# A change to a kernel

A Trainium2 kernel in Tile for eight cores. Each change is traced through the code before it is run; then its result is given, and at the end why.

## The inputs

From the reference program:

~~~python
D_MODEL = 1024
BATCH = 1
SEQ = 256
DEPTH = 2
GRID_W = 64
CTX_LEN = 256
RET_HEADS = 4
RET_DK = 128
RET_DV = 256
RET_CHUNK = 128
RET_GAMMA_EXP0 = 5
NA_HEADS = 8
NA_DH = 64
NA_KH_MAX = 8
NA_KW = 16
FOU_GROUPS = 4
FOU_DG = 128
N_BRANCH = 3
D_FF = 2816
ROPE_BASE = 10000.0
LN_EPS = 1e-6
RET_QK_W = RET_HEADS * RET_DK
RET_V_W = RET_HEADS * RET_DV
NA_W = NA_HEADS * NA_DH
FOU_W = FOU_GROUPS * FOU_DG
SPLIT_SIZES = (RET_QK_W, RET_QK_W, RET_V_W, RET_V_W, NA_W, NA_W, NA_W, FOU_W, N_BRANCH * D_MODEL)
SPLIT_POINTS = tuple(sum(SPLIT_SIZES[:i + 1]) for i in range(len(SPLIT_SIZES) - 1))
D_IN = sum(SPLIT_SIZES)
DEEPNORM_ALPHA = (2 * DEPTH) ** 0.25
DEEPNORM_BETA = (8 * DEPTH) ** -0.25
kernel_name = 'hybrid_retention_natten_fnet_prefix_trunk'
~~~

The reference program's inputs, by name, type and shape, before any split over the cores:

~~~text
x: bfloat16 [1, 256, 1024]
c: bfloat16 [1, 1024]
ctx: bfloat16 [1, 256, 1024]
c_ctx: bfloat16 [1024]
ada_w: bfloat16 [2, 1024, 9216]
ada_b: bfloat16 [2, 9216]
ln_w: bfloat16 [2, 3, 1024]
ln_b: bfloat16 [2, 3, 1024]
ffa_w1: bfloat16 [2, 1024, 2816]
ffa_w3: bfloat16 [2, 1024, 2816]
ffa_w2: bfloat16 [2, 2816, 1024]
mix_w_in: bfloat16 [2, 1024, 8192]
ret_decay_logit: bfloat16 [2, 2, 4]
ret_gn_w: bfloat16 [2, 1024]
ret_gn_b: bfloat16 [2, 1024]
ret_w_out: bfloat16 [2, 1024, 1024]
na_rpb: bfloat16 [2, 8, 15, 31]
na_w_out: bfloat16 [2, 512, 1024]
fou_w_out: bfloat16 [2, 512, 1024]
mix_w_o: bfloat16 [2, 1024, 1024]
ffb_w1: bfloat16 [2, 1024, 2816]
ffb_w3: bfloat16 [2, 1024, 2816]
ffb_w2: bfloat16 [2, 2816, 1024]
~~~

## The kernel

This version passes the check below. Parts that the changes do not touch are left out, as marked.

~~~python
import numpy as np
import ml_dtypes
from concourse import mybir
import concourse.bass as bass
bf = mybir.dt.bfloat16
f32 = mybir.dt.float32
i32 = mybir.dt.int32
ALU = mybir.AluOpType
ACTF = mybir.ActivationFunctionType
G = [list(range(8))]
C8 = ("core_a", "core_b", "hbm")
ALPHA = float(4 ** 0.25)
EPS = 1e-6
NBF = ml_dtypes.bfloat16
def input_shard_spec():
    return {
        "c": (None, C8),
        "c_ctx": (C8,),
        "ada_w": (None, C8, None),
        "ffa_w1": (None, None, C8),
        "ffa_w3": (None, None, C8),
        "ffa_w2": (None, C8, None),
# ... lines 23 to 34 left out
def _tables():
    p = np.arange(128)
    T = {}
# ... lines 38 to 53 left out
    ang = 2 * np.pi * np.outer(p, p) / 128.0
    sc = 1.0 / np.sqrt(256.0 * 128.0)
    cd = np.stack([np.cos(ang) * sc, -np.sin(ang) * sc], 1)
    T["dftd"] = cd.reshape(128, 2, 2, 64).transpose(0, 2, 1, 3).reshape(128, 2, 128)
    msk = np.full((128, 2, 256), -1e30)
    for qt in range(2):
        for pp in range(128):
            c = pp % 64
            st = min(max(c - 8, 0), 48)
            for i in range(4):
                msk[pp, qt, i * 64 + st : i * 64 + st + 16] = 0.0
    T["msk"] = msk
    m = (np.arange(2)[None, :] * 128 + p[:, None])[:, :, None]
    T["expo"] = n[None, None, :] - m
    order = ["ident", "rot", "cs", "dftn", "msk", "expo"]
    A = {"all": np.concatenate([T[k].reshape(128, -1) for k in order], 1), "dftd": T["dftd"]}
    return {k: np.ascontiguousarray(v.astype(NBF)) for k, v in A.items()}
NTB = 2816
def kernel(tc, ins, outs):
    nc = tc.nc
    V, S, PE, GP, SY = nc.vector, nc.scalar, nc.tensor, nc.gpsimd, nc.sync
    T = {k: nc.inline_tensor(v, name="tb_" + k) for k, v in _tables().items()}
    pid = SY.partition_id()
    from contextlib import ExitStack
    es = ExitStack()
    with es:
        cst = es.enter_context(tc.sbuf_pool(name="cst", bufs=1))
        wp = es.enter_context(tc.sbuf_pool(name="wp", bufs=2))
        ap = es.enter_context(tc.sbuf_pool(name="ap", bufs=2))
        sp = es.enter_context(tc.sbuf_pool(name="sp", bufs=2))
        pm = es.enter_context(tc.psum_pool(name="pm", bufs=4))
        py = es.enter_context(tc.psum_pool(name="py", bufs=2))
        pz = es.enter_context(tc.psum_pool(name="pz", bufs=1))
        class Driver:
            def __init__(self):
                self.gens, self.now, self.done = [], 0, set()
            def add(self, prio, gen):
                self.gens.append([prio, 0 if not self.gens else self.now, None, gen])
                self.gens.sort(key=lambda g: g[0])
            def run(self):
                while self.gens:
                    for g in self.gens:
                        if g[2] is not None and g[2] in self.done:
                            g[1], g[2] = max(g[1], self.now), None
                    free = [g for g in self.gens if g[2] is None]
                    ready = [g for g in free if g[1] <= self.now]
                    if not ready:
                        self.now = min(g[1] for g in free)
                        continue
                    g = ready[0]
                    try:
                        r = next(g[3])
                    except StopIteration:
                        self.gens.remove(g)
                        continue
                    if isinstance(r, str):
                        g[2] = r
                    else:
                        self.now += r[0]
                        g[1] = self.now + r[1]
        D = Driver()
        cnt = [0]
        def nm(s):
            cnt[0] += 1
            return f"{s}{cnt[0]}"
        def ptile(shape, dt=f32):
            return pm.tile(shape, dt, tag="mm", name=nm("mm"))
        def stile(shape, dt, tag, bufs=None):
            if bufs:
                return sp.tile(shape, dt, tag=tag, name=nm(tag), bufs=bufs)
            return sp.tile(shape, dt, tag=tag, name=nm(tag))
        cv = cst.tile([128, 2], bf, name="cv")
        S.dma_start(out=cv[:, 0:1], in_=ins["c"].rearrange("a p -> p a"))
        S.dma_start(out=cv[:, 1:2], in_=ins["c_ctx"].rearrange("(p a) -> p a", a=1))
        tb = cst.tile([128, NTB], bf, name="tb")
        ident = tb[:, 0:128]
        S.dma_start(out=ident, in_=T["all"][:, 0:128])
        pkb = cst.tile([72, 2, 128], bf, name="pkb")
        S.dma_start(out=pkb[:], in_=ins["ada_b"].rearrange("l (m p) -> m l p", p=128))
        DEPTH = 3
        chain = []
        def bulk(out, in_):
            i = SY.dma_start(out=out, in_=in_)
            if len(chain) >= DEPTH:
                tc.add_manual_dep(
                    i.ins,
                    chain[-DEPTH].ins.name,
                    mybir.DependencyInfo(mybir.DependencyClass.Sync, mybir.DependencyReason.DATA),
                    reason="bulk loads in turn",
                )
            chain.append(i)
        ada = {}
        def load_ada(l, q):
            t = wp.tile([128, 3072], bf, tag="ada", name=nm("ada"), bufs=2)
            for e in range(2):
                bulk(t[:, e * 1536 : e * 1536 + 1536], ins["ada_w"][l, :, 3072 * q + e * 1536 : 3072 * q + e * 1536 + 1536])
            ada[l, q] = t
        def load_ffn(w1, w3, w2, l):
            a = wp.tile([128, 8, 352], bf, tag="w1", name=nm("w1"), bufs=2)
            for e in range(2):
                bulk(a[:, 4 * e : 4 * e + 4], ins[w1][l, 512 * e : 512 * e + 512].rearrange("(k p) c -> p k c", p=128))
            b = wp.tile([128, 8, 352], bf, tag="w3", name=nm("w3"), bufs=2)
            for e in range(2):
                bulk(b[:, 4 * e : 4 * e + 4], ins[w3][l, 512 * e : 512 * e + 512].rearrange("(k p) c -> p k c", p=128))
            c = wp.tile([128, 3, 1024], bf, tag="w2", name=nm("w2"), bufs=2)
            for e in range(2):
                bulk(c[:, e, :], ins[w2][l, 128 * e : 128 * e + 128])
            bulk(c[0:96, 2, :], ins[w2][l, 256:352])
            return a, b, c
        NW = 1344
        O_RQ, O_RK, O_RG, O_G, O_NQ, O_V = 0, 128, 256, 384, 768, 896
        def load_mix(l):
            t = wp.tile([128, 8, NW], bf, tag="win", name=nm("win"), bufs=1)
            src = ins["mix_w_in"][l]
            hd = pid // 2
            def seg(o, off, w):
                bulk(t[:, :, o : o + w], src[:, bass.ds(off, w)].rearrange("(k p) c -> p k c", p=128))
# ... lines 171 to 181 left out
            wr = wp.tile([128, 8, 128], bf, tag="wr", name=nm("wr"))
            bulk(wr[:], ins["ret_w_out"][l].rearrange("(k p) c -> p k c", p=128))
            wn = wp.tile([128, 8, 128], bf, tag="wn", name=nm("wn"))
            bulk(wn[0:64], ins["na_w_out"][l].rearrange("(k p) c -> p k c", p=64))
            bulk(wn[64:128], ins["fou_w_out"][l].rearrange("(k p) c -> p k c", p=64))
            wo = wp.tile([128, 1024], bf, tag="wo", name=nm("wo"))
# ... lines 188 to 191 left out
        for st, nme in ((0, "x"), (1, "ctx")):
            t = ap.tile([128, 2, 1024], bf, tag=f"rv{st}", name=nm("xrow"), bufs=1)
            xrow.append(t)
        bulk(xrow[0][:], ins["x"][0].rearrange("(a p) d -> p a d", p=128))
        Wa0 = load_ffn("ffa_w1", "ffa_w3", "ffa_w2", 0)
        bulk(xrow[1][:], ins["ctx"][0].rearrange("(a p) d -> p a d", p=128))
        xo = cst.tile([64, 1024], bf, name="xo")
        for st, nme in ((0, "x"), (1, "ctx")):
            SY.dma_start(out=xo[32 * st : 32 * st + 32, :], in_=ins[nme][0, bass.ds(pid * 32, 32), :])
        load_ada(0, 1)
        pk = cst.tile([104, 128], bf, name="pk")
# ... lines 203 to 206 left out
        lg = cst.tile([1, 4], bf, name="lg")
        S.dma_start(out=lg[:], in_=ins["ret_decay_logit"].rearrange("l d h -> h (l d)"))
        bulk(tb[:, 128:NTB], T["all"][:, 128:NTB])
        dftd = cst.tile([128, 128], bf, name="dftd")
# ... lines 211 to 213 left out
        dftn = tb[:, 768:1792].rearrange("p (a b) -> p a b", a=2)
        msk = tb[:, 1792:2304].rearrange("p (a b) -> p a b", a=2)
        expo = tb[:, 2304:2816]
        onesb = cst.tile([128, 32], bf, name="onesb")
        V.memset(onesb[:], 1.0)
        mhalf = cst.tile([128, 2], f32, name="mhalf")
        V.memset(mhalf[:], -0.5)
        idf = cst.tile([128, 128], f32, name="idf")
        V.tensor_copy(idf[:], ident)
        one1 = cst.tile([1, 128], bf, name="one1")
        V.memset(one1[:], 1.0)
        onef = cst.tile([1, 32], f32, name="onef")
        V.memset(onef[:], 1.0)
        epsf = cst.tile([1, 2], f32, name="epsf")
        V.memset(epsf[:, 0:1], EPS)
        V.memset(epsf[:, 1:2], 0.0)
        cf = cst.tile([128, 2], f32, name="cf")
        S.activation(cf[:], cv[:], ACTF.Tanh, scale=0.5)
        cf2 = cst.tile([128, 2], f32, name="cf2")
        V.scalar_tensor_tensor(cf2[:], cf[:], 1.0, cv[:], ALU.add, ALU.mult)
        cb = cst.tile([128, 4], bf, name="cb")
        V.tensor_scalar(cb[:, 0:2], cf2[:], 0.5, None, ALU.mult)
        V.scalar_tensor_tensor(cb[:, 2:4], cf2[:], 0.5, cb[:, 0:2], ALU.mult, ALU.subtract)
        pkT = cst.tile([128, 104], f32, name="pkT")
        abT = cst.tile([128, 2, 72], f32, name="abT")
        def load_ab():
            pt2 = pm.tile([128, 2, 72], bf, tag="mm", name=nm("pl"))
            for l in range(2):
                PE.transpose(pt2[:, l, :], pkb[:, l, :], ident[0:72, 0:72])
            V.tensor_copy(abT[:], pt2[:])
        def load_params():
            pt = pm.tile([128, 104], bf, tag="mm", name=nm("pl"))
            PE.transpose(pt[:, 0:100], pk[0:100, :], ident[0:100, 0:100])
            V.tensor_copy(pkT[:, 0:100], pt[:, 0:100])
        def lnw(l, j):
            return pkT[:, (l * 3 + j) * 8 : (l * 3 + j) * 8 + 8]
        def lnb(l, j):
            return pkT[:, 48 + (l * 3 + j) * 8 : 48 + (l * 3 + j) * 8 + 8]
        mods = [cst.tile([128, 9, 8, 2], f32, name=f"mods{l}") for l in range(2)]
        def ada_part(l, j0, j1, mul=None):
            n = (j1 - j0) * 16
            ps = pm.tile([128, 24, 4], f32, tag="mm", name=nm("pl"))
            for b in range(j0 * 8, j1 * 8):
                PE.matmul(ps[:, b - j0 * 8, :], ada[l, j0 // 3][:, (b - j0 * 8) * 128 : (b - j0 * 8) * 128 + 128], cb[:], start=True, stop=True)
            yield 700, 300
            mp = stile([128, n], f32, "mp", 1)
            pc = stile([128, n // 2, 2], f32, "mc", 1)
            V.tensor_copy(pc[:], ps[:, :, 0:2])
            V.tensor_tensor(mp[:].rearrange("p (b v) -> p b v", v=2), pc[:], ps[:, :, 2:4], ALU.add)
            rc = stile([128, 8, n], f32, "mr", 1)
            with tc.collective(replica_groups=G, shared_outs=[rc[:]], sems=1, stream="m") as cc:
                (r,) = cc.sems
                inc = cc.remote_dma_broadcast_einops(rc[:], mp[:], remote_sem=r, repeat="R p f -> S p R f")
                cc.wait_inc(r, inc, acquire=[rc[:]])
            yield 0, 4000
            mv = mods[l][:, j0:j1].rearrange("p j t v -> p (j t) v")
            mv1 = mods[l][:, j0:j1].rearrange("p j t v -> p (j t v)")
            V.tensor_reduce(mv1, rc[:].rearrange("p r f -> p f r"), mybir.AxisListType.X, ALU.add)
            V.tensor_tensor(mv, mv, abT[:, l, j0 * 8 : j1 * 8].unsqueeze(2).to_broadcast([128, n // 2, 2]), ALU.add)
            for j in range(j0, j1):
                q = mods[l][:, j]
                if j % 3 == 1:
                    V.tensor_scalar(q, q, 1.0, None, ALU.add)
                elif j % 3 == 2:
                    V.tensor_scalar(q, q, 0.5 if j == 5 else 0.25, None, ALU.mult)
            D.done.add(f"mods{l}{j0 // 3}")
        def bc(v, w=32):
            return v.unsqueeze(2).to_broadcast([128, 8, w])
        def bcr(v, w=32):
            return v.unsqueeze(1).to_broadcast([128, 8, w])
        IS_D = 1.0 / 1024.0
        LNC = {}
        def prep_ln():
            w, b = pkT[:, 0:48], pkT[:, 48:96]
            C = cst.tile([128, 48, 8], bf, name="lnc")
            V.memset(C[:, :, 0], -IS_D)
            V.memset(C[:, :, 4], IS_D)
            V.tensor_scalar(C[:, :, 1], w, IS_D, None, ALU.mult)
            V.scalar_tensor_tensor(C[:, :, 2], w, 2 * IS_D, w, ALU.mult, ALU.mult)
            V.scalar_tensor_tensor(C[:, :, 3], w, 2 * IS_D, b, ALU.mult, ALU.mult)
            V.scalar_tensor_tensor(C[:, :, 5], w, IS_D, w, ALU.mult, ALU.mult)
            V.tensor_scalar(C[:, :, 6], b, IS_D, None, ALU.mult)
            V.scalar_tensor_tensor(C[:, :, 7], b, IS_D, b, ALU.mult, ALU.mult)
            ps = pm.tile([128, 384], f32, tag="mm", name=nm("pl"))
            PE.matmul(ps[0:32, :], onesb[:], C[:].rearrange("p a c -> p (a c)"), start=True, stop=True)
            Q = cst.tile([32, 6, 8], f32, name="lnq")
            V.tensor_reduce(Q[:], ps[0:32, :].rearrange("p (a t c) -> p a c t", a=6, t=8), mybir.AxisListType.X, ALU.add)
            K = cst.tile([32, 6, 6], f32, name="lnk")
            V.tensor_copy(K[:, :, 0], Q[:, :, 1])
            V.tensor_copy(K[:, :, 1], Q[:, :, 5])
            V.tensor_copy(K[:, :, 2], Q[:, :, 3])
            V.tensor_copy(K[:, :, 3], Q[:, :, 6])
            V.tensor_scalar(K[:, :, 4], Q[:, :, 6], 2.0, None, ALU.mult)
            sq = stile([32, 6], f32, "lsq", 1)
            V.tensor_tensor(sq[:], Q[:, :, 6], Q[:, :, 6], ALU.mult)
            V.scalar_tensor_tensor(K[:, :, 5], Q[:, :, 7], EPS, sq[:], ALU.add, ALU.subtract)
            for i in range(6):
                LNC[i // 3, i % 3] = (C[:, 8 * i : 8 * i + 8], K[:, i])
        cvT = cst.tile([128, 8, 2, 6], f32, name="cvT")
        cvB = cst.tile([128, 8, 2, 32], bf, name="cvB")
        V.memset(cvB[:], 0.0)
        CVS = {}
        def prep_cv(l, jn, nxt):
            c = cvT[:]
            bw = lnw(l, jn).unsqueeze(2).to_broadcast([128, 8, 2])
            bb = lnb(l, jn).unsqueeze(2).to_broadcast([128, 8, 2])
            if nxt is None:
                GP.memset(c[:, :, :, 0:4], 0.0)
                GP.tensor_copy(c[:, :, :, 4], bw)
                GP.tensor_copy(c[:, :, :, 5], bb)
            else:
                sc, sh = mods[nxt[0]][:, 3 * nxt[1] + 1], mods[nxt[0]][:, 3 * nxt[1]]
                GP.tensor_tensor(c[:, :, :, 0], sc, bw, ALU.mult)
                GP.tensor_tensor(c[:, :, :, 1], sc, bb, ALU.mult)
                GP.tensor_copy(c[:, :, :, 2], sc)
                GP.tensor_copy(c[:, :, :, 3], sh)
                GP.tensor_scalar(c[:, :, :, 4], bw, ALPHA, None, ALU.mult)
                GP.tensor_scalar(c[:, :, :, 5], bb, ALPHA, None, ALU.mult)
            V.tensor_copy(cvB[:, :, :, 0:6], c)
            V.tensor_tensor(cvB[:, :, :, 6:12], c, cvB[:, :, :, 0:6], ALU.subtract)
            V.tensor_copy(cvB[:, :, :, 12:18], cvB[:, :, :, 0:6])
            yield 0, 2000
            CV = wp.tile([64, 1024], bf, tag="cv", name=nm("cv"), bufs=2)
            pt = pm.tile([64, 1024], bf, tag="mm", name=nm("pl"))
            for t in range(8):
                PE.transpose(pt[:, t * 128 : t * 128 + 128], cvB[:, t].rearrange("p a b -> p (a b)"), ident)
            S.activation(CV[:], pt[:], ACTF.Copy)
            CVS[l, jn] = CV
            D.done.add(f"cv{l}{jn}")
            yield 500, 0
        def rowsum(z):
            zz = stile([128, 8, 2, 32], bf, "zz")
            V.tensor_copy(zz[:, :, 0, :], z)
            S.activation(zz[:, :, 1, :], z, ACTF.Square)
            return zz
        CF = []
        for st in range(2):
            t = cst.tile([32, 4, 6], f32, name=f"cf{st}")
            V.memset(t[:], 0.0)
            V.memset(t[:, 1, 3:4], 1.0)
            V.memset(t[:, 3, 5:6], 1.0)
            CF.append(t)
        CB = [cst.tile([32, 4, 18], bf, name=f"cb{st}") for st in range(2)]
        def gather_h(st, mine):
            h = ap.tile([128, 8, 8, 32], bf, tag=f"h{st}", name=nm("h"), bufs=1)
            with tc.collective(replica_groups=G, shared_outs=[h[:]], sems=1, stream=f"h{st}") as cc:
                (r,) = cc.sems
                inc = cc.remote_dma_broadcast_einops(h[:], mine[:], remote_sem=r, repeat="R p k n -> S p k R n")
                cc.wait_inc(r, inc, acquire=[h[:]])
            return h
        def first_norm(st):
            xr = xrow[st]
            bs = stile([128, 2, 2, 6], f32, "fbs", 1)
            mv = stile([128, 2, 2], f32, "fmv", 1)
            for a in range(2):
                for e in range(2):
                    V.bn_stats(bs[:, a, e], xr[:, a, e * 512 : e * 512 + 512])
                V.bn_aggr(mv[:, a], bs[:, a])
            ve = stile([128, 2], f32, "ve")
            V.tensor_scalar(ve[:], mv[:, :, 1], EPS, None, ALU.add)
            rr = stile([128, 2], f32, "gr")
            GP.tensor_tensor(rr[:], ve[:], mhalf[:], ALU.pow)
            nb = stile([128, 1], f32, "fnb")
            V.scalar_tensor_tensor(nb[:], mv[:, 1, 0:1], -1.0, rr[:, 1:2], ALU.mult, ALU.mult)
            xn = ap.tile([128, 2, 1024], bf, tag=f"src{st}", name=nm("xn"), bufs=1)
            S.activation(xn[:, 1], xr[:, 1], ACTF.Identity, scale=rr[:, 1:2], bias=nb[:])
            V.tensor_scalar(xn[:, 0], xr[:, 0], mv[:, 0, 0:1], rr[:, 0:1], ALU.subtract, ALU.mult)
            out = []
            for q in range(2):
                pt = ptile([128, 4, 256], bf)
                for t in range(4):
                    for a in range(2):
                        PE.transpose(pt[:, t, a * 128 : a * 128 + 128], xn[:, a, (4 * q + t) * 128 : (4 * q + t) * 128 + 128], ident)
                out.append(pt)
            return out
        def first_h(st, pts):
            h = ap.tile([128, 8, 8, 32], bf, tag=f"h{st}", name=nm("h"), bufs=1)
            for t in range(8):
                o = h[:, t].rearrange("p r n -> p (r n)")
                i = pts[t // 4][:, t % 4, :]
                a, b = mods[0][:, 1, t, st : st + 1], mods[0][:, 0, t, st : st + 1]
                if t % 2:
                    S.activation(o, i, ACTF.Identity, scale=a, bias=b)
                else:
                    V.tensor_scalar(o, i, a, b, ALU.mult, ALU.add)
            return h
        def resid0(st, s):
            u = stile([128, 256], f32, f"u{st}", 1)
            V.tensor_scalar(u[:].rearrange("p (a b) -> p a b", a=8), s, ALPHA, None, ALU.mult)
            ps = pz.tile([128, 256], f32, tag=f"z{st}", name=nm("pz"))
            PE.matmul(ps[:], idf[:], u[:], start=True, stop=False)
            return ps
        def rows_of(st, g, pt):
            o = 32 * st
            c, b = CF[st][:, g : g + 2], CB[st]
            V.tensor_copy(b[:, g : g + 2, 0:12].rearrange("p g (a c) -> p g a c", a=2), c.unsqueeze(2).to_broadcast([32, 2, 2, 6]))
            V.tensor_tensor(b[:, g : g + 2, 12:18], c, b[:, g : g + 2, 0:6], ALU.subtract)
            for e in range(2):
                PE.matmul(pt[o : o + 18, e * 32 : e * 32 + 32], b[:, g + e, :], ident[0:32, 0:32], start=True, stop=True)
            rc = stile([64, 64], bf, f"rc{st}{g}", 1)
            V.tensor_copy(rc[o : o + 18, :], pt[o : o + 18, 0:64])
            return rc[o : o + 18, :]
        def boundary(st, src, ps, l, jn, nxt):
            rv = ap.tile([128, 8, 8, 32], bf, tag=f"rv{st}", name=nm("rv"), bufs=1)
            with tc.collective(replica_groups=G, shared_outs=[rv[:]], sems=1, stream=f"r{st}") as cc:
                (r,) = cc.sems
                inc = cc.remote_dma_broadcast_einops(rv[:], src[:], remote_sem=r, rearrange="R p S k n -> S p R k n")
# ... lines 421 to 429 left out
            yield 900, 900
            yield f"cv{l}{jn}"
            C, K = LNC[l, jn]
            CV = CVS[l, jn][32 * st : 32 * st + 18]
            cf = CF[st]
            pt = pm.tile([128, 256], f32, tag="mm", name=nm("pl"))
# ... lines 436 to 440 left out
            yield 450, 0
            sm = stile([32, 6], f32, "st")
            V.tensor_copy(sm[:], pt[0:32, 0:6])
            v = stile([32, 1], f32, "vr")
            V.scalar_tensor_tensor(v[:], sm[:, 0:1], sm[:, 0:1], sm[:, 4:5], ALU.mult, ALU.subtract, reverse1=True)
            GP.tensor_tensor(cf[:, 2, 4:5], v[:], mhalf[0:32, 0:1], ALU.pow)
            r0 = cf[:, 2, 4:5]
            if nxt is not None:
                uaq = stile([32, 3], f32, "uaq")
                V.scalar_tensor_tensor(uaq[:], K[:, 0:3], sm[:, 0:1], sm[:, 1:4], ALU.mult, ALU.add)
                pp = stile([32, 4], f32, "ppq")
                V.scalar_tensor_tensor(pp[:, 0:1], uaq[:, 1:2], sm[:, 0:1], sm[:, 5:6], ALU.mult, ALU.add)
                V.scalar_tensor_tensor(pp[:, 2:3], uaq[:, 0:1], K[:, 4:5], uaq[:, 2:3], ALU.mult, ALU.subtract, reverse1=True)
                V.scalar_tensor_tensor(pp[:, 1:2], uaq[:, 0:1], uaq[:, 0:1], pp[:, 0:1], ALU.mult, ALU.subtract, reverse1=True)
                V.tensor_scalar(pp[:, 3:4], pp[:, 1:2], r0, pp[:, 2:3], ALU.mult, ALU.add)
                v2 = stile([32, 2], f32, "v2")
                V.tensor_scalar(v2[:, 0:1], pp[:, 3:4], r0, K[:, 5:6], ALU.mult, ALU.add)
                GP.tensor_tensor(cf[:, 1, 1:2], v2[:, 0:1], mhalf[0:32, 0:1], ALU.pow)
                V.scalar_tensor_tensor(v2[:, 1:2], uaq[:, 0:1], r0, K[:, 3:4], ALU.mult, ALU.add)
            V.tensor_tensor(cf[:, 3, 4:5], r0, sm[:, 0:1], ALU.mult)
            h = None
            if nxt is not None:
                r2 = cf[:, 1, 1:2]
                V.tensor_scalar(cf[:, 0:2, 0], cf[:, 2:4, 4], r2, None, ALU.mult)
                V.tensor_scalar(cf[:, 1, 2:3], v2[:, 1:2], r2, -1.0, ALU.mult, ALU.mult)
                yield 0, 4000
                rc = rows_of(st, 0, pm.tile([128, 64], f32, tag="mm", name=nm("pl")))
                yield 60, 350
                P = ptile([128, 8, 64])
                for t in range(8):
                    PE.matmul(P[:, t, :], CV[:, t * 128 : t * 128 + 128], rc, start=True, stop=True)
                a = stile([128, 8, 32], f32, "ma", 1)
                V.tensor_tensor(a[:], z, P[:, :, 0:32], ALU.mult)
                mine = ap.tile([128, 8, 32], bf, tag=f"mine{st}", name=nm("mine"))
                V.tensor_tensor(mine[:], a[:], P[:, :, 32:64], ALU.add)
                h = gather_h(st, mine)
                t_h = D.now + 4400
            else:
                yield 0, 1000
            rc = rows_of(st, 2, pm.tile([128, 64], f32, tag="mm", name=nm("pl")))
            yield 500, 350
            if nxt is None:
                P = ptile([128, 8, 64])
                for t in range(8):
                    PE.matmul(P[:, t, :], CV[:, t * 128 : t * 128 + 128], rc, start=True, stop=True)
                a = stile([128, 8, 32], f32, "ma", 1)
                V.tensor_tensor(a[:], z, P[:, :, 0:32], ALU.mult)
                yield 400, 1000
                fb = stile([128, 8, 32], bf, "fb", 1)
                V.tensor_tensor(fb[:], a[:], P[:, :, 32:64], ALU.add)
                return fb, None
            P = ptile([128, 8, 32])
            for t in range(8):
                PE.matmul(P[:, t, :], CV[:, t * 128 : t * 128 + 128], rc[:, 0:32], start=True, stop=True)
            u = stile([128, 256], f32, f"u{st}", 1)
            V.tensor_tensor(u[:].rearrange("p (a b) -> p a b", a=8), z, P[:], ALU.mult)
            yield 400, 1200
            ps = pz.tile([128, 256], f32, tag=f"z{st}", name=nm("pz"))
            PE.matmul(ps[:], idf[:], u[:], start=True, stop=False)
            for t in range(8):
                PE.matmul(ps[:, t * 32 : t * 32 + 32], CV[:, t * 128 : t * 128 + 128], rc[:, 32:64], start=False, stop=False)
            yield 700, max(0, t_h - D.now - 700)
            return ps, h
        evc = [0]
        def proj_out(st, lhs, rhs, nk, gate):
            src = ap.tile([128, 8, 8, 32], bf, tag=f"src{st}", name=nm("src"), bufs=1)
            for t2 in range(4):
                ps = py.tile([128, 2, 256], f32, tag="py", name=nm("py"))
                for q in range(2):
                    t = t2 * 2 + q
                    for k in range(nk):
                        PE.matmul(ps[:, q, :], lhs(k, t), rhs(k), start=(k == 0), stop=(k == nk - 1))
                for q in range(2):
                    t = t2 * 2 + q
                    o = src[:, :, t, :]
                    i = ps[:, q, :].rearrange("p (s n) -> p s n", s=8)
                    g = gate[:, t : t + 1]
                    if t % 4 != 3:
                        S.activation(o, i, ACTF.Copy, scale=g)
                    else:
                        V.tensor_scalar(o, i, g, None, ALU.mult)
                yield 2 * nk * 107, 0
            yield 0, 800
            return src
        def ffn(st, h, W, gate):
            w1, w3, w2 = W
            gt = stile([128, 3, 256], bf, f"g{st}", 1)
            for m in range(3):
                mw = 128 if m < 2 else 96
                ps = ptile([128, 2, 256])
                for wi, w in ((0, w1), (1, w3)):
                    for k in range(8):
                        PE.matmul(ps[0:mw, wi, :], w[:, k, m * 128 : m * 128 + mw], h[:, k].rearrange("p r n -> p (r n)"), start=(k == 0), stop=(k == 7))
                th = stile([128, 256], f32, "th", 2)
                S.activation(th[0:mw], ps[0:mw, 0, :], ACTF.Tanh, scale=0.5)
                u = stile([128, 256], f32, "u")
                V.scalar_tensor_tensor(u[0:mw], th[0:mw], 1.0, ps[0:mw, 0, :], ALU.add, ALU.mult)
                V.tensor_tensor(gt[0:mw, m, :], u[0:mw], ps[0:mw, 1, :], ALU.mult)
                yield 16 * 107, (1100 if m == 2 else 0)
            def kw(k):
                return 128 if k < 2 else 96
            return (yield from proj_out(
                st,
                lambda k, t: w2[0 : kw(k), k, t * 128 : t * 128 + 128],
                lambda k: gt[0 : kw(k), k, :],
                3,
                gate,
            ))
        DMX = [None, None]
        DMC = [None, None]
        BIAS = [None, None]
        def prep_masks():
            ps = pm.tile([128, 4], f32, tag="mm", name=nm("pl"))
            PE.matmul(ps[:], one1[:], lg[:], start=True, stop=True)
            lgv = cst.tile([128, 4], f32, name="lgv")
            V.tensor_copy(lgv[:], ps[:])
            ab = cst.tile([128, 4], f32, name="lab")
            S.activation(ab[:], lgv[:], ACTF.Abs)
            ex = cst.tile([128, 4], f32, name="lex")
            S.activation(ex[:], ab[:], ACTF.Exp, scale=-1.0)
            ln = cst.tile([128, 4], f32, name="lln")
            S.activation(ln[:], ex[:], ACTF.Ln, bias=1.0)
            gl = cst.tile([128, 4], f32, name="lgl")
            V.scalar_tensor_tensor(gl[:], lgv[:], 0.0, ln[:], ALU.min, ALU.subtract)
            lsc = cst.tile([128, 1], f32, name="lsc")
            V.memset(lsc[:], float(-0.5 * np.log(128.0)))
            for l in range(2):
                lf, lb = gl[:, 2 * l : 2 * l + 1], gl[:, 2 * l + 1 : 2 * l + 2]
                nb = cst.tile([128, 3], f32, name=f"nb{l}")
                V.tensor_scalar(nb[:, 0:1], lb, -1.0, None, ALU.mult)
                V.scalar_tensor_tensor(nb[:, 1:2], lf, 256.0, lsc[:], ALU.mult, ALU.add)
                V.scalar_tensor_tensor(nb[:, 2:3], lb, 256.0, lsc[:], ALU.mult, ALU.add)
                t0 = wp.tile([128, 512], f32, tag="mk0", name=nm("mk"), bufs=1)
                V.tensor_scalar(t0[:], expo, 0.0, lf, ALU.max, ALU.mult)
                t1 = wp.tile([128, 512], f32, tag="mk1", name=nm("mk"), bufs=1)
                V.tensor_scalar(t1[:], expo, 0.0, nb[:, 0:1], ALU.min, ALU.mult)
                V.tensor_tensor(t1[:], t1[:], t0[:], ALU.add)
                dx = cst.tile([128, 2, 256], bf, name=f"dmx{l}")
                S.activation(dx[:].rearrange("p a b -> p (a b)"), t1[:], ACTF.Exp, bias=lsc[:])
                t2 = wp.tile([128, 512], f32, tag="mk0", name=nm("mk"), bufs=1)
                S.activation(t2[:], expo, ACTF.Exp, bias=nb[:, 1:2], scale=lf)
                t3 = wp.tile([128, 512], f32, tag="mk1", name=nm("mk"), bufs=1)
                S.activation(t3[:], expo, ACTF.Exp, bias=nb[:, 2:3], scale=nb[:, 0:1])
                dc = cst.tile([128, 2, 256], bf, name=f"dmc{l}")
                V.tensor_tensor(dc[:].rearrange("p a b -> p (a b)"), t2[:], t3[:], ALU.add)
                DMX[l], DMC[l] = dx, dc
        def prep_bias():
            rt = cst.tile([14, 128], bf, name="rpbt")
            V.memset(rt[:], 0.0)
            for l in range(2):
                S.dma_start(out=rt[7 * l : 7 * l + 7, 48:79], in_=ins["na_rpb"][l, 0, 4:11, :])
            scr0 = nc.dram_tensor("rpb_scr0", [14, 128], bf)
            scr = nc.dram_tensor("rpb_scr", [14, 64, 128], bf)
            SY.dma_start(out=scr0[:, :], in_=rt[:])
            SY.dma_start(out=scr[:, :, :], in_=scr0[:, :].unsqueeze(1).to_broadcast([14, 64, 128]))
            base = scr[:, :, :]
            for l in range(2):
                bt = wp.tile([128, 2, 256], bf, tag="braw", name=nm("braw"))
                for r in range(4):
                    off = (7 * l + 3 - r) * 64 * 128 + 63
                    src = bass.AP(base.tensor, off, [[127, 64], [64 * 128, 4], [1, 64]])
                    SY.dma_start(
                        out=bt[64 * (r % 2) : 64 * (r % 2) + 64, r // 2, :].rearrange("p (i c) -> p i c", i=4),
                        in_=src,
                    )
                b = cst.tile([128, 2, 256], bf, name=f"bias{l}")
                V.tensor_tensor(b[:], bt[:], msk[:], ALU.add)
                BIAS[l] = b
        def mixer_proj(st, l, h, win, full):
            R = {}
            lv = lambda o, k: win[:, k, o : o + 128]
            def mm(o, ps):
                for k in range(8):
                    PE.matmul(ps, lv(o, k), h[:, k].rearrange("p r n -> p (r n)"), start=(k == 0), stop=(k == 7))
            key = f"{st}"
            kr = ap.tile([128, 2, 256], f32, tag="qk" + key, name=nm("qk"), bufs=1)
            ps = ptile([128, 2, 256])
            if full:
                mm(O_RQ, ps[:, 0, :])
            mm(O_RK, ps[:, 1, :])
            if full:
                S.activation(kr[:], ps[:], ACTF.Copy)
            else:
                S.activation(kr[:, 1], ps[:, 1], ACTF.Copy)
            R["qk"] = kr
            yield (1700 if full else 860), 0
            vw = 448 if full else 320
            vt = ap.tile([128, 2, 448], bf, tag="v" + key, name=nm("v"), bufs=1)
            for nt in range(2):
                ps = ptile([128, 448])
                for k in range(8):
                    PE.matmul(ps[:, 0:vw], h[:, k, 4 * nt : 4 * nt + 4].rearrange("p r n -> p (r n)"), win[:, k, O_V : O_V + vw], start=(k == 0), stop=(k == 7))
                if nt == 0:
                    S.activation(vt[:, nt, 0:vw], ps[:, 0:vw], ACTF.Copy)
                else:
                    V.tensor_copy(vt[:, nt, 0:vw], ps[:, 0:vw])
                yield (1500 if full else 1100), 0
                if st == 0 and nt == 0:
                    p2 = ptile([128, 512])
                    PE.matmul(p2[:], rotf[:], kr[:].rearrange("p a b -> p (a b)"), start=True, stop=True)
                    a = stile([128, 2, 256], f32, "ob", 1)
                    V.tensor_tensor(a[:], p2[:].rearrange("p (a b) -> p a b", a=2), cs[:, 1, :].unsqueeze(1).to_broadcast([128, 2, 256]), ALU.mult)
                    V.tensor_tensor(kr[:], kr[:], cs[:, 0, :].unsqueeze(1).to_broadcast([128, 2, 256]), ALU.mult)
                    V.tensor_tensor(kr[:], kr[:], a[:], ALU.add)
                    yield 860, 0
            R["v"] = vt
            nqk = ap.tile([64, 2, 256], bf, tag="nqk" + key, name=nm("nqk"), bufs=1)
            ps = ptile([128, 256])
            mm(O_NQ, ps[:])
            V.tensor_copy(nqk[:, 1, :], ps[64:128, :])
            if full:
                V.tensor_scalar(nqk[:, 0, :], ps[0:64, :], 0.125, None, ALU.mult)
            R["nqk"] = nqk
            yield 860, 0
            def gates():
                ps = ptile([128, 256])
                mm(O_RG, ps[:])
                th = stile([128, 256], f32, "th", 2)
                S.activation(th[:], ps[:], ACTF.Tanh, scale=0.5)
                sg = ap.tile([128, 256], f32, tag="sg" + key, name=nm("sg"), bufs=1)
                V.scalar_tensor_tensor(sg[:], th[:], 1.0, ps[:], ALU.add, ALU.mult)
                R["sg"] = sg
                D.done.add(f"sg{l}{st}")
                yield 860, 0
                tg = ap.tile([128, 3, 256], bf, tag="tg" + key, name=nm("tg"), bufs=1)
                for b in range(3):
                    ps = ptile([128, 256])
                    mm(O_G + 128 * b, ps[:])
                    S.activation(tg[:, b, :], ps[:], ACTF.Tanh, scale=0.5)
                    yield 860, 0
                R["tg"] = tg
                D.done.add(f"tg{l}{st}")
            if full:
                D.add(1 + 2 * st, gates())
            D.done.add(f"R{l}{st}")
            return R
        def gather_o(st, om, w):
            ro = ap.tile([128, 8, 256], bf, tag=f"ro{w}", name=nm("ro"), bufs=1)
            with tc.collective(replica_groups=G, shared_outs=[ro[:]], sems=1, stream=f"o{w}") as cc:
                (r,) = cc.sems
                inc = cc.remote_dma_broadcast_einops(ro[:], om[:], remote_sem=r, repeat="R p n -> S p R n")
                cc.wait_inc(r, inc, acquire=[ro[:]])
            return ro
        def mixer_core(st, l, R, RC):
            omr = ap.tile([128, 256], bf, tag=f"omr{st}", name=nm("omr"), bufs=1)
            omn = ap.tile([128, 256], bf, tag=f"omn{st}", name=nm("omn"), bufs=1)
            srcs = [(R, DMX[l])] + ([(RC, DMC[l])] if RC is not None else [])
            ats = []
            for Q, dm in srcs:
# ... lines 690 to 692 left out
                at = stile([128, 2, 256], bf, "at", 4)
                V.tensor_tensor(at[:], ps[:], dm[:], ALU.mult)
                ats.append((at, Q["v"]))
                yield 860, 0
            nk = 512 if RC is not None else 256
            pT = stile([128, 4, 256], bf, "pT", 1)
            pns = []
            for qt in range(2):
# ... lines 701 to 714 left out
                V.tensor_scalar(pn[:, 0:nk], pe_[:, 0:nk], rs[:], None, ALU.mult)
                pns.append(pn)
                yield 400, 0
            po = ptile([128, 2, 256])
# ... lines 719 to 733 left out
            gr = stile([128, 2], f32, "gr")
            GP.tensor_tensor(gr[:], ve[:], mhalf[:], ALU.pow)
            on = stile([128, 2, 128], bf, "on", 1)
            for nt in range(2):
# ... lines 738 to 773 left out
        def mixer_out(st, l, ro, R, W, gate):
# ... lines 775 to 796 left out
            yield 0, 900
            return (yield from proj_out(st, lambda k, t: wo[:, t * 128 : t * 128 + 128], lambda k: y[:], 1, gate))
        X, CX = 0, 1
        rotf = cst.tile([128, 128], f32, name="rotf")
        ps = [None, None]
        Wa = [Wa0, None]
        Wb = [None, None]
        Wm = [None, None]
        RR = {}
        res = {}
        def gate(l, j, st):
            return mods[l][:, 3 * j + 2, :, st]
        def start_residual():
            pxt = pm.tile([128, 8, 64], bf, tag="mm", name="pxt")
            for t in range(8):
                PE.transpose(pxt[:, t, :], xo[:, t * 128 : t * 128 + 128], ident[0:64, 0:64])
            for st in range(2):
                ps[st] = resid0(st, pxt[:, :, st * 32 : st * 32 + 32])
        def stream(st):
            if st == CX:
                yield 0, 9000
            pts = first_norm(st)
            yield 1800, 0
            yield "mods00"
            h = first_h(st, pts)
            yield 0, 1500
            for l in range(2):
                src = yield from ffn(st, h, Wa[l], gate(l, 0, st))
                pz_, h = yield from boundary(st, src, ps[st], l, 0, (l, 1))
                yield f"mixw{l}"
                R = RR[l, st] = yield from mixer_proj(st, l, h, Wm[l][0], l == 0 or st == X)
                if st == CX and l == 1:
                    return
                yield f"masks"
                if st == X:
                    yield f"R{l}{CX}"
                    while (l, CX) not in RR:
                        yield 0, 100
                ro = yield from mixer_core(st, l, R, RR[l, CX] if st == X else None)
                src = yield from mixer_out(st, l, ro, R, Wm[l], gate(l, 1, st))
                ps[st], h = yield from boundary(st, src, pz_, l, 1, (l, 2))
                src = yield from ffn(st, h, Wb[l], gate(l, 2, st))
                ps[st], h = yield from boundary(st, src, ps[st], l, 2, (1, 0) if l == 0 else None)
            res["out"] = ps[st]
        def aux():
            load_ab()
            yield from ada_part(0, 0, 3)
            start_residual()
            Wm[0] = load_mix(0)
            load_ada(0, 2)
            load_params()
            prep_ln()
            yield 500, 0
            yield from ada_part(0, 3, 6)
            yield from prep_cv(0, 0, (0, 1))
            V.tensor_copy(rotf[:], rot)
            Wb[0] = load_ffn("ffb_w1", "ffb_w3", "ffb_w2", 0)
            load_ada(1, 0)
            Wa[1] = load_ffn("ffa_w1", "ffa_w3", "ffa_w2", 1)
            load_ada(1, 1)
            D.done.add("mixw0")
            yield 0, 6000
            prep_masks()
            prep_bias()
            D.done.add("masks")
            yield 0, 4000
            yield from ada_part(0, 6, 9)
            yield from prep_cv(0, 1, (0, 2))
            load_ada(1, 2)
            yield 0, 20000
            yield from ada_part(1, 0, 3)
            yield from prep_cv(0, 2, (1, 0))
            yield 0, 10000
            Wm[1] = load_mix(1)
            D.done.add("mixw1")
            Wb[1] = load_ffn("ffb_w1", "ffb_w3", "ffb_w2", 1)
            yield from ada_part(1, 3, 6)
            yield from prep_cv(1, 0, (1, 1))
            yield 0, 10000
            yield from ada_part(1, 6, 9)
            yield from prep_cv(1, 1, (1, 2))
            yield from prep_cv(1, 2, None)
        D.add(0, stream(X))
        D.add(2, stream(CX))
        D.add(-1, aux())
        ET = mybir.EngineType
        with tc.manual_schedule(engines={ET.PE, ET.Pool}):
            D.run()
        fb = res["out"]
        pt = pm.tile([32, 8, 128], bf, tag="mm", name="pt")
        for t in range(8):
            PE.transpose(pt[:, t, :], fb[:, t, :], ident)
        fr = stile([32, 1024], bf, "pT", 1)
        V.tensor_copy(fr[:], pt[:].rearrange("p a b -> p (a b)"))
        fo = wp.tile([32, 8, 1024], bf, tag="win", name="fo", bufs=1)
        with tc.collective(replica_groups=G, shared_outs=[fo[:]], sems=1, stream="h0") as cc:
            (r,) = cc.sems
            inc = cc.remote_dma_broadcast_einops(fo[:], fr[:], remote_sem=r, repeat="R p f -> S p R f")
            cc.wait_inc(r, inc, acquire=[fo[:]])
        SY.dma_start(out=outs[0][0].rearrange("(r p) d -> p r d", p=32), in_=fo[:])
~~~

## The check

Each version is built for the chip and then run in the instruction-level simulator with its race detector on. The run must end, and the outputs must be finite and agree with the reference within bounds. A version can fail by a data race, a semaphore race, a deadlock, NaN or inf, wrong values, a read of memory that it has not written, or a refusal by the build. The simulator fills memory that was never written with NaN and refuses most reads of bytes that still belong to an earlier tile. Tile gives a tile its slot at its first write; tiles of one tag take their slots in the order in which the code first writes them, while other ready work may be reordered; a deadlock over slots is found when the kernel is built.

## Change 1, to the kernel above

~~~diff
--- before.py
+++ after.py
@@ -318,22 +318,22 @@
             bw = lnw(l, jn).unsqueeze(2).to_broadcast([128, 8, 2])
             bb = lnb(l, jn).unsqueeze(2).to_broadcast([128, 8, 2])
             if nxt is None:
-                GP.memset(c[:, :, :, 0:4], 0.0)
-                GP.tensor_copy(c[:, :, :, 4], bw)
-                GP.tensor_copy(c[:, :, :, 5], bb)
+                V.memset(c[:, :, :, 0:4], 0.0)
+                V.tensor_copy(c[:, :, :, 4], bw)
+                V.tensor_copy(c[:, :, :, 5], bb)
             else:
                 sc, sh = mods[nxt[0]][:, 3 * nxt[1] + 1], mods[nxt[0]][:, 3 * nxt[1]]
-                GP.tensor_tensor(c[:, :, :, 0], sc, bw, ALU.mult)
-                GP.tensor_tensor(c[:, :, :, 1], sc, bb, ALU.mult)
-                GP.tensor_copy(c[:, :, :, 2], sc)
-                GP.tensor_copy(c[:, :, :, 3], sh)
-                GP.tensor_scalar(c[:, :, :, 4], bw, ALPHA, None, ALU.mult)
-                GP.tensor_scalar(c[:, :, :, 5], bb, ALPHA, None, ALU.mult)
+                V.tensor_tensor(c[:, :, :, 0], sc, bw, ALU.mult)
+                V.tensor_tensor(c[:, :, :, 1], sc, bb, ALU.mult)
+                V.tensor_copy(c[:, :, :, 2], sc)
+                V.tensor_copy(c[:, :, :, 3], sh)
+                V.tensor_scalar(c[:, :, :, 4], bw, ALPHA, None, ALU.mult)
+                V.tensor_scalar(c[:, :, :, 5], bb, ALPHA, None, ALU.mult)
             V.tensor_copy(cvB[:, :, :, 0:6], c)
             V.tensor_tensor(cvB[:, :, :, 6:12], c, cvB[:, :, :, 0:6], ALU.subtract)
             V.tensor_copy(cvB[:, :, :, 12:18], cvB[:, :, :, 0:6])
             yield 0, 2000
-            CV = wp.tile([64, 1024], bf, tag="cv", name=nm("cv"), bufs=2)
+            CV = wp.tile([64, 1024], bf, tag="cv", name=nm("cv"), bufs=3)
             pt = pm.tile([64, 1024], bf, tag="mm", name=nm("pl"))
             for t in range(8):
                 PE.transpose(pt[:, t * 128 : t * 128 + 128], cvB[:, t].rearrange("p a b -> p (a b)"), ident)
@@ -499,6 +499,7 @@
             PE.matmul(ps[:], idf[:], u[:], start=True, stop=False)
             for t in range(8):
                 PE.matmul(ps[:, t * 32 : t * 32 + 32], CV[:, t * 128 : t * 128 + 128], rc[:, 32:64], start=False, stop=False)
+            D.done.add(f"bd{st}{l}{jn}")
             yield 700, max(0, t_h - D.now - 700)
             return ps, h
         evc = [0]
@@ -562,6 +563,7 @@
             S.activation(ln[:], ex[:], ACTF.Ln, bias=1.0)
             gl = cst.tile([128, 4], f32, name="lgl")
             V.scalar_tensor_tensor(gl[:], lgv[:], 0.0, ln[:], ALU.min, ALU.subtract)
+            yield 100, 2000
             lsc = cst.tile([128, 1], f32, name="lsc")
             V.memset(lsc[:], float(-0.5 * np.log(128.0)))
             for l in range(2):
@@ -575,16 +577,21 @@
                 t1 = wp.tile([128, 512], f32, tag="mk1", name=nm("mk"), bufs=1)
                 V.tensor_scalar(t1[:], expo, 0.0, nb[:, 0:1], ALU.min, ALU.mult)
                 V.tensor_tensor(t1[:], t1[:], t0[:], ALU.add)
+                yield 100, 1500
                 dx = cst.tile([128, 2, 256], bf, name=f"dmx{l}")
                 S.activation(dx[:].rearrange("p a b -> p (a b)"), t1[:], ACTF.Exp, bias=lsc[:])
                 t2 = wp.tile([128, 512], f32, tag="mk0", name=nm("mk"), bufs=1)
                 S.activation(t2[:], expo, ACTF.Exp, bias=nb[:, 1:2], scale=lf)
+                yield 100, 1500
                 t3 = wp.tile([128, 512], f32, tag="mk1", name=nm("mk"), bufs=1)
                 S.activation(t3[:], expo, ACTF.Exp, bias=nb[:, 2:3], scale=nb[:, 0:1])
+                yield 100, 1500
                 dc = cst.tile([128, 2, 256], bf, name=f"dmc{l}")
                 V.tensor_tensor(dc[:].rearrange("p a b -> p (a b)"), t2[:], t3[:], ALU.add)
                 DMX[l], DMC[l] = dx, dc
-        def prep_bias():
+                yield 100, 1500
+        def prep_bias1():
+            raw = []
             rt = cst.tile([14, 128], bf, name="rpbt")
             V.memset(rt[:], 0.0)
             for l in range(2):
@@ -603,8 +610,11 @@
                         out=bt[64 * (r % 2) : 64 * (r % 2) + 64, r // 2, :].rearrange("p (i c) -> p i c", i=4),
                         in_=src,
                     )
+                raw.append(bt)
+            yield 100, 12000
+            for l in range(2):
                 b = cst.tile([128, 2, 256], bf, name=f"bias{l}")
-                V.tensor_tensor(b[:], bt[:], msk[:], ALU.add)
+                V.tensor_tensor(b[:], raw[l][:], msk[:], ALU.add)
                 BIAS[l] = b
         def mixer_proj(st, l, h, win, full):
             R = {}
@@ -856,8 +866,8 @@
             load_ada(1, 1)
             D.done.add("mixw0")
             yield 0, 6000
-            prep_masks()
-            prep_bias()
+            yield from prep_masks()
+            yield from prep_bias1()
             D.done.add("masks")
             yield 0, 4000
             yield from ada_part(0, 6, 9)
@@ -871,16 +881,22 @@
             D.done.add("mixw1")
             Wb[1] = load_ffn("ffb_w1", "ffb_w3", "ffb_w2", 1)
             yield from ada_part(1, 3, 6)
+            yield "bd000"
+            yield "bd100"
             yield from prep_cv(1, 0, (1, 1))
             yield 0, 10000
             yield from ada_part(1, 6, 9)
+            yield "bd001"
+            yield "bd101"
             yield from prep_cv(1, 1, (1, 2))
+            yield "bd002"
+            yield "bd102"
             yield from prep_cv(1, 2, None)
         D.add(0, stream(X))
         D.add(2, stream(CX))
         D.add(-1, aux())
         ET = mybir.EngineType
-        with tc.manual_schedule(engines={ET.PE, ET.Pool}):
+        with tc.manual_schedule(engines={ET.PE, ET.Pool, ET.DVE, ET.Activation}):
             D.run()
         fb = res["out"]
         pt = pm.tile([32, 8, 128], bf, tag="mm", name="pt")
~~~

### Trace

1. The diff, hunk by hunk.
 - `prep_cv`: nine ops on `cvT` move from `GP` to `V`; tag "cv" in `wp` goes from `bufs=2` to `bufs=3`.
 - `boundary`: adds `D.done.add(f"bd{st}{l}{jn}")` after the last CV matmuls of the path with a next norm.
 - `prep_masks` becomes a generator: one yield at the top, four per layer; tags "mk0", "mk1", names `dmx`, `dmc`.
 - `prep_bias` becomes generator `prep_bias1`: both "braw" tiles are kept in `raw`, then a yield, then the adds.
 - `aux`: `yield from` for both, and six waits on bd names.
 - `manual_schedule` gains `ET.DVE` and `ET.Activation`, so Vector and Scalar instructions keep code order inside `D.run()`.

2. Moved ops: are they legal on Vector? `c` is `cvT[:]`, f32 [128, 8, 2, 6] in SBUF. `bw` and `bb` are broadcasts of `pkT`, and `sc`, `sh` come from `mods`, all SBUF, f32, starting at partition 0. The Trainium skill's VectorE page warns of hangs where two SBUF inputs start in different quadrants; here both start in quadrant 0. The next reader is `V.tensor_copy(cvB[:, :, :, 0:6], c)`, now on the same engine. The same page says draining does not make a same-engine read after write safe, but Tile tracks RAW and emits the semaphores. The operands close.

3. Who writes `pkT` and `mods` before `prep_cv`? `load_params()` precedes the first `prep_cv(0, 0, (0, 1))`. `ada_part(0, 3, 6)` fills mods[0] rows 3 to 5 before it. `prep_cv(0, 2, (1, 0))` follows `ada_part(1, 0, 3)`. Each source is written earlier in `aux`.

4. With Scalar in code order, does the CV write ever wait for a read that stands later? `S.activation(CV[:], pt[:], ACTF.Copy)` is the first write of the slot. The six tiles are cv00, cv01, cv02, cv10, cv11, cv12. With three slots cv10 needs cv00 free. Its readers are the two boundaries with l=0, jn=0, for st 0 and 1. `yield "bd000"` and `yield "bd100"` precede `prep_cv(1, 0, ...)`, and the names are added after the matmul with `rc[:, 32:64]`, the last CV read on that path. cv11 takes cv01's slot after bd001 and bd101; cv12 takes cv02's after bd002 and bd102. Every old read is thus earlier in code, and the PE order is manual too.

5. Can the six waits starve the driver, whose `min(...)` fails on an empty `free`? bd000 and bd100 need cv00, made long before. bd001 and bd101 need cv01, which follows `ada_part(0, 6, 9)`, ahead of the waits. bd002 and bd102 need cv02, also ahead. Stream CX runs all of layer 0, hence adds bd100, bd101 and bd102; its return is in layer 1, after boundary (1,0). While `aux` waits, the streams need only cv and mods made already, plus "masks", "mixw0" and "mixw1". "mixw1" is added before the first bd wait. No circle of names appears.

6. Masks: does any name arrive too late? X and CX each yield "masks" before `mixer_core`, and "masks" is added after both generators end. The added delays sum to roughly 2000 + 2·4·1500 + 12000 plus 900 of busy time, so `DMX`, `DMC` and `BIAS` are filled for both layers first. The lists are indexed only after that wait.

7. Mask slots, one each for mk0 and mk1. l=0: t0 in mk0 is read by the t1 add; t1 in mk1 is read by the `dx` Exp; t2 reuses mk0 after the add in code; t3 reuses mk1 after `dx`; `dc` reads t2 and t3. l=1: t0 reuses mk0 after `dc`. Every reuse follows the last read in code, so in-order Vector and Scalar only wait on earlier work. The PSUM tile `ps` is copied to `lgv` before the first yield.

8. "braw" holds two tiles alive at once now. The pool `wp` has `bufs=2` and the tag sets no other count, so both fit, and no third is made. `raw[l][:]` names the right tile.

9. In general, an in-order engine can deadlock where a first write waits for a read placed later in code. Which tiles live across yields? In PSUM tag "mm" with four slots: two `pts` per stream, the `ada_part` tile, and one `pt` per boundary. X drops its pts in `first_h` after "mods00". That name comes at about 700 + 300 + 4000 on the clock plus X's 1800, while CX starts at about 9000. CX then holds two, `ada_part` may hold one, and `ffn` holds one, reading it before it yields. That is four, and slots come from a free pool, so a slot remains.

10. Two-slot tags shared by the streams: "zz" has at most one live tile per stream, so two suffice however the streams interleave. "st", "vr", "uaq", "ppq", "v2" are made and used with no yield between them. "th" is read before the yield in `ffn` and `gates`. "ma" and "ob" in the printed lines are consumed before a yield.

11. Among the single-slot tags used by both streams are "pT" and "on" in `mixer_core`, which is partly left out. Could CX's first write of pT stand in code between X's write and X's read? X has priority 0, CX has 2. The printed yields there are `860, 0` and `400, 0`, with zero delay, so X is ready again at once and CX does not enter there. Yields in the unseen lines are not known, and this remains a risk of deadlock without a printed line that shows it.

12. DMA reuse: `load_ada(1, 1)` takes the slot of (0,2), whose reader `ada_part(0, 6, 9)` comes later in code. The write is a `SY.dma_start`, and the sync engine is not in the manual set. The bias DMAs on SY are outside the bulk chain, so the adds in `prep_bias1` do not depend on it. The later wait is met by PE work that needs only earlier loads. `load_mix(1)` and the w1, w3, w2 reloads are likewise DMA writes on SY.

13. Collectives: do in-order Vector waits block a peer? In `ada_part` the send from `mp` precedes the reduce of `rc` in code on every core. All eight run the same order, so each send depends only on earlier work.

14. Space: "cv" grows by one [64, 1024] bf16 tile, 2048 bytes per partition, and nothing else grows. The total cannot be formed from the printed lines.

15. Weighing: the change alters order rather than arithmetic, so a fault would most likely be a deadlock over slots. The riskiest new access is the Scalar write of CV in code order. The lines `yield "bd000"` through `yield "bd102"` with `bufs=3` close it exactly. What is open is the interleaving inside `mixer_core`. The forecast is a pass, with deadlock as the leading alternative.

Verdict before the run: it passes the check (chance of passing: 75 in 100).

### Result

The version passed the check.

## Why change 1 passed

A near version deadlocked:

~~~text
concourse.bass_interp.DeadlockException: Deadlock detected!
Tile cv427_2539 (needed by I-2549, InstActivation from kernel.py::340) is waiting for a slot of tag 'cv' of pool 'wp' (bufs=2); all of that tag's slots are held by cv363_2136, cv409_2442.
If the tiles on a line above must be live at the same time, raise bufs= for their tag or give some of them another tag.
Core 0, ins I-2586, InstActivation from kernel.py::535 deadlocked waiting for instruction I-2549, InstActivation from kernel.py::340 to start in instruction I-2586
[cut]
~~~

From that version to this one:

~~~diff
--- before.py
+++ after.py
@@ -334,5 +334,5 @@
             V.tensor_copy(cvB[:, :, :, 12:18], cvB[:, :, :, 0:6])
             yield 0, 2000
-            CV = wp.tile([64, 1024], bf, tag="cv", name=nm("cv"), bufs=2)
+            CV = wp.tile([64, 1024], bf, tag="cv", name=nm("cv"), bufs=3)
             pt = pm.tile([64, 1024], bf, tag="mm", name=nm("pl"))
             for t in range(8):
@@ -500,4 +500,5 @@
             for t in range(8):
                 PE.matmul(ps[:, t * 32 : t * 32 + 32], CV[:, t * 128 : t * 128 + 128], rc[:, 32:64], start=False, stop=False)
+            D.done.add(f"bd{st}{l}{jn}")
             yield 700, max(0, t_h - D.now - 700)
             return ps, h
@@ -881,8 +882,14 @@
             Wb[1] = load_ffn("ffb_w1", "ffb_w3", "ffb_w2", 1)
             yield from ada_part(1, 3, 6)
+            yield "bd000"
+            yield "bd100"
             yield from prep_cv(1, 0, (1, 1))
             yield 0, 10000
             yield from ada_part(1, 6, 9)
+            yield "bd001"
+            yield "bd101"
             yield from prep_cv(1, 1, (1, 2))
+            yield "bd002"
+            yield "bd102"
             yield from prep_cv(1, 2, None)
         D.add(0, stream(X))
~~~

The weak point is the first write of each "cv" tile, `S.activation(CV[:], pt[:], ACTF.Copy)`. Once `ET.Activation` is in `manual_schedule`, Scalar keeps code order. If this write waits for a slot, every later Scalar instruction waits too.

The near version shows this. It had `bufs=2` and no bd waits. I-2549, the CV copy for cv427, waited for a slot while cv363 and cv409 held both, and I-2586 waited for I-2549. Counting from the printed hunk positions, I-2586 at line 535 is the `ffn` Tanh. In the printed code only `boundary`'s matmuls read a CV, and a stream's boundary follows its `ffn`. A slot that never frees means that such a read stood behind I-2549: a cycle. The message does not name those readers.

Now `bufs=3` holds cv00, cv01 and cv02 without reuse; cv02 has no bd wait before it. cv10, cv11 and cv12 are each preceded by two waits. `D.done.add(f"bd{st}{l}{jn}")` follows the last CV matmul, so both streams' reads of an old tile are placed before its slot is rewritten.

The rule, from the code and message: on an engine held in code order, a first write must not need a release that itself depends on work placed behind that write. The starting kernel also had `bufs=2` and no waits, but Scalar was not manual, so its ready work could pass a waiting CV write. Either half of the fix alone is not run.

On a chip. No chip run of this version is shown, and a pass in the simulator leaves that open.

The trace in hindsight. The forecast was right; step 4 decided it. Step 5, "the streams need only": X also waits for `R{l}{CX}`. This is harmless, since CX adds that name with what `aux` has already made.

Step 6, "900 of busy time": ten yields of 100 make 1000.

Step 9, "CX starts at about 9000": X's first yield leaves the clock at 2500, so CX resumes no earlier than 11500. The name mods00 comes at 6500, not 6800, because the 300 passes inside X's 1800. "so a slot remains": its own count of four fills `bufs=4`, leaving 0.

Step 10, "consumed before a yield": on the `nxt is None` path, `yield 400, 1000` stands between the write of "ma" and its read; the "mm" tile `P`, missing from step 9's list, also lives across it. This is harmless: X gets there only after `R1{CX}`, and CX then returns.

Step 11 rested on left-out `mixer_core` lines and never asked whether X could enter between CX's "pT" write and read; step 10's "zz" rests partly on left-out lines. The pass settles these doubts, and step 14's space, for this build and check.

Step 12, "do not depend on it": the adds in `prep_bias1` also read `msk`, which `bulk(tb[:, 128:NTB], T["all"][:, 128:NTB])` loads, so they do depend on the bulk chain. That load stands early in the chain, so this is harmless.

To carry over. When an engine is put under `manual_schedule`, list each tile it writes first and check that no release that slot needs depends on work placed behind that write, through enough `bufs` or an explicit wait in the driver.
